# A change to a kernel

A Trainium2 kernel in raw Bass. Each change is traced through the code before it is run; then its result is given, and at the end why.

## The inputs

From the reference program:

~~~python
D_MODEL = 1024
BATCH = 1
SEQ = 2048
DEPTH = 1
CTX_LEN = 256
GRID_W = 64
CONV_WIDTH = 512
HGRN_WIDTH = 512
MIX_WIDTH = CONV_WIDTH + HGRN_WIDTH
HGRN_HEAD_DIM = 128
HGRN_HEADS = HGRN_WIDTH // HGRN_HEAD_DIM
CONV_K = 31
CONV_PAD = (CONV_K - 1) // 2
CHUNK = 64
N_EXPERTS = 16
EXPERT_FF = D_MODEL
CAPACITY_FACTOR = 2
N_MOD = 6
EPS = 1e-6
OFF_CONV_A = 0
OFF_CONV_B = OFF_CONV_A + CONV_WIDTH
OFF_Q = OFF_CONV_B + CONV_WIDTH
OFF_I = OFF_Q + HGRN_WIDTH
OFF_FF = OFF_I + HGRN_WIDTH
OFF_FB = OFF_FF + HGRN_WIDTH
OFF_G = OFF_FB + HGRN_WIDTH
IN_COLS = OFF_G + HGRN_WIDTH
kernel_name = 'hymba_conformer_hgrn2_ecmoe_dit'
_drawn_inputs = setup_inputs
def setup_inputs(seed: int = 0) -> dict:
    key = jax.random.key(seed)
    ks = jax.random.split(key, 21)
    f32 = jnp.float32
    def nrm(k, shape, scale):
        return jax.random.normal(k, shape, f32) * scale
    return {
        'x': nrm(ks[0], (BATCH, SEQ, D_MODEL), 1.0),
        'c': nrm(ks[1], (BATCH, D_MODEL), 1.0),
        'ctx': nrm(ks[2], (BATCH, CTX_LEN, D_MODEL), 1.0),
        'c_ctx': nrm(ks[3], (D_MODEL,), 1.0),
        'ada_w': nrm(ks[4], (DEPTH, D_MODEL, N_MOD * D_MODEL), D_MODEL ** -0.5),
        'ada_b': nrm(ks[5], (DEPTH, N_MOD * D_MODEL), 0.02),
        'norm1_g': 1.0 + nrm(ks[6], (DEPTH, D_MODEL), 0.02),
        'w_in': nrm(ks[7], (DEPTH, D_MODEL, IN_COLS), D_MODEL ** -0.5),
        'conv_taps': nrm(ks[8], (DEPTH, CONV_K, CONV_WIDTH), CONV_K ** -0.5),
        'conv_bias': nrm(ks[9], (DEPTH, CONV_WIDTH), 0.02),
        'conv_ln_g': 1.0 + nrm(ks[10], (DEPTH, CONV_WIDTH), 0.02),
        'conv_ln_b': nrm(ks[11], (DEPTH, CONV_WIDTH), 0.02),
        'hgrn_lb_logits': nrm(ks[12], (DEPTH + 1, 2, HGRN_WIDTH), 0.5),
        'hgrn_norm_g': 1.0 + nrm(ks[13], (DEPTH, HGRN_WIDTH), 0.02),
        'w_out': nrm(ks[14], (DEPTH, MIX_WIDTH, D_MODEL), MIX_WIDTH ** -0.5),
        'norm2_g': 1.0 + nrm(ks[15], (DEPTH, D_MODEL), 0.02),
        'router_w': nrm(ks[16], (DEPTH, D_MODEL, N_EXPERTS), D_MODEL ** -0.5),
        'w_gate': nrm(ks[17], (DEPTH, N_EXPERTS, D_MODEL, EXPERT_FF), D_MODEL ** -0.5),
        'w_up': nrm(ks[18], (DEPTH, N_EXPERTS, D_MODEL, EXPERT_FF), D_MODEL ** -0.5),
        'w_down': nrm(ks[19], (DEPTH, N_EXPERTS, EXPERT_FF, D_MODEL), EXPERT_FF ** -0.5),
        'final_g': 1.0 + nrm(ks[20], (D_MODEL,), 0.02),
    }
def setup_inputs(seed=0):
    import zlib
    import numpy as np
    out = dict(_drawn_inputs(seed))
    spreads = {}
    factors = {'ctx': 6.908,
     'c_ctx': 5.569,
     'norm1_g': 2.703,
     'conv_bias': 16.882,
     'conv_ln_g': 34.736,
     'conv_ln_b': 38.463,
     'hgrn_norm_g': 13.742,
     'final_g': 8.747,
     'norm2_g': 8.0}
    for name, (base, spread) in spreads.items():
        noise = np.random.default_rng([zlib.crc32(name.encode()), seed]).standard_normal(out[name].shape)
        drawn = base * np.exp(spread * noise) if base else spread * noise
        out[name] = __import__('jax').numpy.asarray(drawn.astype(out[name].dtype))
    for name, factor in factors.items():
        out[name] = (out[name] * factor).astype(out[name].dtype)
    return out
~~~

## The kernel

This version passes the check below. Parts that the changes do not touch are left out, as marked.

~~~python
from contextlib import ExitStack
import concourse.bass as bass
from concourse import mybir
F32 = mybir.dt.float32
BF16 = mybir.dt.bfloat16
I32 = mybir.dt.int32
U32 = mybir.dt.uint32
ACT = mybir.ActivationFunctionType
ALU = mybir.AluOpType
AX = mybir.AxisListType
P = 128
D = 1024
KD = D // P
T = 2048
TC = 256
NT = T // P
SEG = 512
# ... lines 18 to 25 left out
CH = 32
NE = 16
CAP = 2 * T // NE
EPS = 1e-6
COL_A, COL_B, COL_Q, COL_I, COL_FF, COL_FB, COL_G = [512 * j for j in range(7)]
ROWW = D + NE
NOT_A_SLOT = 1000.0
class Mem:
    def __init__(self, nc, ctx, side=None):
        self.nc, self.ctx, self.side = nc, ctx, side
    def sb(self, name, shape, dt=F32):
        return self.ctx.enter_context(self.nc.sbuf_tensor(name, shape, dt, side=self.side))
    def ps(self, name, shape, dt=F32):
        return self.ctx.enter_context(self.nc.psum_tensor(name, shape, dt))
    def sem(self, name):
        return self.nc.alloc_semaphore(name)
    def sems(self, name, n):
        return [self.sem(f"{name}{i}") for i in range(n)]
def wait(engine, sem, value):
    if not (isinstance(value, int) and value <= 0):
        engine.wait_ge(sem, value)
# ... lines 47 to 57 left out
def modulate_stage(nc, K, I, scr, CW_):
    NCH = 4
# ... lines 60 to 62 left out
    with nc.cleanup_on_exit(), ExitStack() as ctx:
# ... lines 64 to 76 left out
        junk = m.sb("junk", [P, D], BF16)
# ... lines 78 to 84 left out
        c_in, col_in, adab_in, ada_in, x_in = (m.sem("c_in"), m.sem("col_in"), m.sem("adab_in"), m.sems("ada_in", NCH + 2),
                                               m.sems("x_in", len(groups)))
        c_th, c_sil, c_mix, row_out = m.sem("c_th"), m.sem("c_sil"), m.sem("c_mix"), m.sem("row_out")
        mod_ps, mod_sb, modc_ps, modc_sb = m.sem("mod_ps"), m.sem("mod_sb"), m.sem("modc_ps"), m.sem("modc_sb")
        a1_ok, ss_ok, std_ok, rstd_ok, xn_ok = m.sem("a1_ok"), m.sem("ss_ok"), m.sem("std_ok"), m.sem("rstd_ok"), m.sem("xn_ok")
        tp_ps, hf_ok, hi_ok, lod_ok, lop_ok = (m.sem("tp_ps"), m.sem("hf_ok"), m.sem("hi_ok"), m.sem("lod_ok"),
# ... lines 91 to 113 left out
        with nc.Block() as block:
# ... lines 115 to 153 left out
            def _(act):
# ... lines 155 to 160 left out
                def square(g, j):
# ... lines 162 to 168 left out
                    if j == n - 1:
                        act.wait_ge(ss_ok, t0 + n)
                        act.wait_ge(K["const_ok"], K["n_const"])
                        nc.scalar.activation(ss[:, g, 0:n], ss[:, g, 0:n], ACT.Sqrt, bias=K["eps"][:, 0:1],
                                             scale=1.0 / D).then_inc(std_ok, 1)
# ... lines 174 to 177 left out
                for g, (t0, n) in enumerate(groups):
                    s = 0 if g else 1
                    for k in range(KD):
# ... lines 181 to 184 left out
                        nc.scalar.activation(hf[:, q % 4, 0:n * P], pt[q % 4][:, 0:n * P], ACT.Identity,
                                             bias=modc[:, k, s:s + 1], scale=A1[:, k, s:s + 1]).then_inc(hf_ok, 1)
# ... lines 187 to 256 left out
            def _(pe):
# ... lines 258 to 260 left out
                for n in range(NCH):
                    nc.tensor.matmul(pm[n][0:CH], K["ones"][0:1, 0:CH], adab[0:1, n, :], start=True, stop=False,
                                     skip_group_check=True)
# ... lines 264 to 270 left out
                def columns(q):
# ... lines 272 to 313 left out
        self.st = m.sb("wst", [P, 4, KD, P])
        self.loaded, self.hi_ok, self.lo_ok = m.sems("cw_in", 4), m.sem("cw_hi"), m.sem("cw_lo")
# ... lines 316 to 327 left out
        self.st = st[:, 0:2]
        self.hi = st[:, 2].rearrange("p k n -> p (k n)").bitcast(BF16).rearrange("p (d k n) -> p d k n", d=2, k=KD)
        self.lo = st[:, 3].rearrange("p k n -> p (k n)").bitcast(BF16).rearrange("p (d k n) -> p d k n", d=2, k=KD)
        self.loaded, self.hi_ok, self.lo_ok = m.sems("hw_in", 2), m.sem("hw_hi"), m.sem("hw_lo")
# ... lines 332 to 340 left out
def conv_stage(nc, K, I, scr, CW_, GW_):
# ... lines 342 to 346 left out
    KIND = [("v", j) for j in range(JV)] + [(what, r) for what in "qg" for r in range(HEADS * NSEG)]
# ... lines 348 to 359 left out
    with nc.cleanup_on_exit(), ExitStack() as ctx:
# ... lines 361 to 391 left out
        sx_ok, ss_ok = m.sem("sx_ok"), m.sem("css_ok")
        mu_ps, xc_ok, sq_ok, va_ps, ln_ok, rs_ok = (m.sem("mu_ps"), m.sem("xc_ok"), m.sem("sq_ok"), m.sem("va_ps"),
# ... lines 394 to 417 left out
        with nc.Block() as block:
# ... lines 419 to 473 left out
            def _(act):
# ... lines 475 to 483 left out
                def job(j):
# ... lines 485 to 490 left out
                    rows = slice(0, 1) if KIND[j][0] == "mod" else slice(0, P)
# ... lines 492 to 520 left out
                for n in range(NSEG):
# ... lines 522 to 541 left out
                    for c in range(NCT):
# ... lines 543 to 547 left out
                        nc.scalar.activation(y[:, q % 2], sl, ACT.Identity, bias=lg[:, 1, c:c + 1],
                                             scale=lg[:, 0, c:c + 1]).then_inc(yh_ok, 1)
# ... lines 550 to 561 left out
            def _(dve):
# ... lines 563 to 568 left out
                def gated(c, n):
                    q = c * NSEG + n
                    dve.wait_ge(b_th, q + 1)
                    nc.vector.scalar_tensor_tensor(u[:, c % 2, n * SEG:(n + 1) * SEG], th[:, q % 2], 1.0, pa[q % 2][:],
                                                   ALU.add, ALU.mult).then_inc(u_ok, 1)
# ... lines 574 to 763 left out
def heads_stage(nc, K, I, scr, GW_):
# ... lines 765 to 772 left out
    READ = [2, 1, 3, 0]
# ... lines 774 to 791 left out
    def X(h, i):
# ... lines 793 to 808 left out
    with nc.cleanup_on_exit(), ExitStack() as ctx:
# ... lines 810 to 816 left out
        of = m.sb("of", [P, NSEG, SEG])
# ... lines 818 to 826 left out
        S = m.sb("S", [P, 2, 2, ST, P])
# ... lines 828 to 839 left out
        pout = K["pout"]
# ... lines 841 to 857 left out
        osq_ok, ms_ps, ln_ok, rs_ok = m.sem("osq_ok"), m.sem("ms_ps"), m.sem("hln_ok"), m.sem("hrs_ok")
# ... lines 859 to 890 left out
        with nc.Block() as block:
# ... lines 892 to 992 left out
            def _(act):
# ... lines 994 to 1036 left out
                def turn(h, i):
                    h, i = at(h, i)
                    p, n = i % 2, size(i)
                    wait(act, kt_ps, U(h, i) + 1)
                    wait(act, u_ps, U(h, i - 1))
                    nc.scalar.activation(KT[:, p, 0:n], pk[:, 0:n], ACT.Copy).then_inc(kt_ok, 1)
# ... lines 1043 to 1106 left out
                def last_inverse_root(j):
                    wait(act, ln_ok, LAST * NSEG + j + 1)
                    nc.scalar.activation(lrs[j], lrs[j], ACT.Exp, scale=-0.5).then_inc(rs_ok, 1)
# ... lines 1110 to 1121 left out
            def _(dve):
# ... lines 1123 to 1157 left out
                def decay_q(h, i):
# ... lines 1159 to 1162 left out
                    wait(dve, ee_ok, X(h, i) + 1)
# ... lines 1164 to 1166 left out
                def decay_q_start(h, i):
# ... lines 1168 to 1171 left out
                    wait(dve, qh_ok, X(h, i) + 1)
                    wait(dve, es_ok, U(h, i) + 1)
                    wait(dve, o_ps, X(h, i - 1))
# ... lines 1175 to 1177 left out
                def mask(h, i):
# ... lines 1179 to 1184 left out
                    wait(dve, at_ps, X(h, i) + 1)
                    wait(dve, o_ps, X(h, i - 1))
# ... lines 1187 to 1190 left out
                def chain(h, i):
                    p = i % 2
                    wait(dve, o_ps, X(h, i - 1))
                    wait(dve, u_ps, U(h, i) + 1)
                    wait(dve, es_ok, U(h, i) + 1)
                    for n, t in enumerate(order(i)):
                        d, b, k = state(i, n)
                        rows = pu[:, t * P:(t + 1) * P]
                        wait(dve, ch_ok, C(h, i) + n)
                        if UNITS[i][1] < 0 and n == 0:
                            nc.vector.tensor_copy(S[:, d, b, k, :], rows).then_inc(ch_ok, 1)
# ... lines 1202 to 1205 left out
                def collect(h, i):
# ... lines 1207 to 1211 left out
                    wait(dve, o_ps, X(h, i) + 1)
                    if first[i]:
                        nc.vector.tensor_copy(sl, po[i % 2][:]).then_inc(o_ok, 1)
                    else:
                        j = READ.index(s)
                        wait(dve, o_ok, X(h, i))
# ... lines 1218 to 1221 left out
                        nc.vector.tensor_tensor(of[:, j], sl, po[i % 2][:], ALU.add).then_inc(o_ok, 1)
# ... lines 1223 to 1259 left out
                def last_pre(j):
                    wait(dve, g_in, 16 * HEADS)
                    wait(dve, ng_ok, HEADS)
                    wait(dve, o_ok, X(LAST, 6 + j) + 1)
                    nc.vector.scalar_tensor_tensor(gT[:, seg(j)], of[:, j], ngh[:, 0:1], gT[:, seg(j)], ALU.mult, ALU.mult)\
                        .then_inc(lp_ok, 1)
                def last_scaled(j):
                    wait(dve, lp_ok, j + 1)
                    wait(dve, rs_ok, LAST * NSEG + j + 1)
                    nc.vector.tensor_tensor(of[:, j], gT[:, seg(j)], lrs[j], ALU.mult).then_inc(hm_ok, 1)
                def last_low(j):
                    wait(dve, hmh_ok, LAST * NSEG + j + 1)
                    nc.vector.tensor_tensor(lml[j], of[:, j], lmh[j], ALU.subtract).then_inc(hml_ok, 1)
                def last_split(w):
                    rows = out_rows(w)
# ... lines 1275 to 1294 left out
            def _(pe):
                def project(h, i, mm):
                    h, i = at(h, i)
                    d, n, t0 = UNITS[i][0], size(i), tok0(i)
                    k = mm // 3
                    if mm == 0:
                        wait(pe, w_lo, h * 2 + d + 1)
                        wait(pe, th_ok, U(h, i - 1))
                    w = (whi, whi, wlo)[mm % 3][:, d, k, :]
                    x = K[("hhi", "hlo", "hhi")[mm % 3]][:, k, t0:t0 + n]
                    ins = nc.tensor.matmul(pj[i % 2][:, 0:n], w, x, start=(mm == 0), stop=(mm == 3 * KD - 1))
                    if mm == 3 * KD - 1:
                        ins.then_inc(pj_ps, 1)
# ... lines 1308 to 1315 left out
                def score(h, i, n):
# ... lines 1317 to 1320 left out
                    if n == 0:
                        wait(pe, qh_ok, X(h, i) + 1)
                        wait(pe, kx_ok, X(h, i) * 3 + 3)
                        wait(pe, at_ok, X(h, i))
# ... lines 1325 to 1344 left out
                def output(h, i, mm):
# ... lines 1346 to 1349 left out
                    if mm == 0:
                        wait(pe, at_ok, X(h, i) + 1)
                        wait(pe, qi_ok, X(h, i) + 1)
                        wait(pe, o_ok, X(h, i - 1))
# ... lines 1354 to 1357 left out
                    else:
# ... lines 1359 to 1361 left out
                        ins = nc.tensor.matmul(po[p][:, t * P:(t + 1) * P], S[:, d, b, k, :], QI[:, p, t * P:(t + 1) * P],
                                               start=False, stop=(n == ST - 1), skip_group_check=True)
# ... lines 1364 to 1369 left out
                for i in range(1, 3):
                    for mm in range(3 * KD):
                        project(0, i, mm)
                transposes(0, 0)
                def one(h, prev, cur, nxt):
                    for i in range(NU):
                        ahead = there(i + 3, prev, cur, nxt)
                        for mm in range(ST):
                            if cur:
                                update(h, i, mm)
                            if ahead:
                                project(h, i + 3, mm)
                        for mm in range(2 * ST):
                            if there(i - 1, prev, cur, nxt):
                                output(h, i - 1, mm)
                            if ahead and mm < ST:
                                project(h, i + 3, ST + mm)
# ... lines 1387 to 1392 left out
                        for n in range(ST * BLK):
                            if ahead:
                                project(h, i + 3, 2 * ST + n)
# ... lines 1396 to 1413 left out
                wait(pe, at_ok, X(LAST, NU))
# ... lines 1415 to 1417 left out
def out_products(nc, K, p, c, ks, last_mx):
    cols = slice(c * SEG, (c + 1) * SEG)
    for k in range(KD)[ks]:
        hi, lo = (K["out_mx"][p][:, part, k, :] if k < KD - 1 else last_mx[:, part] for part in range(2))
        out = K["pout"][p][:, c, :]
# ... lines 1423 to 1426 left out
class Selection:
    NCK = P // NE
    W = T // (P // NE)
    STEPS = 15
    EARLY = 4
    def __init__(self, m):
# ... lines 1433 to 1438 left out
        self.before = m.sb("before", [P, P], BF16)
# ... lines 1440 to 1443 left out
        self.x1_out, self.row_out = m.sems("x1_out", 2), m.sems("orow_out", 2)
# ... lines 1445 to 1449 left out
    def second_gate(self, nc, pe, K, part):
        for i in part:
            n, k = divmod(i, KD)
            row = K["pout"][0][0:1, n, :]
# ... lines 1454 to 1459 left out
    def constants(self, nc, pool, K):
        nc.gpsimd.iota(self.apart[:], [[0, self.NCK], [1, NE]], base=P, channel_multiplier=-1).then_inc(self.cst, 1)
# ... lines 1462 to 1464 left out
        pool.wait_ge(self.same_ok, 2)
        nc.gpsimd.affine_select(out=self.before[:], in_=self.same[:], compare_op=ALU.is_ge, fill=0.0, base=-1,
                                pattern=[[1, P]], channel_multiplier=-1).then_inc(self.cst, 1)
    def same_expert(self, nc, dve):
        dve.wait_ge(self.cst, 1)
        nc.vector.tensor_scalar(self.apart[:], self.apart[:], NE - 1, None, ALU.bitwise_and).then_inc(self.same_ok, 1)
        dve.wait_ge(self.same_ok, 1)
        nc.vector.tensor_scalar(self.same[:], self.apart[:], 0.0, None, ALU.is_equal).then_inc(self.same_ok, 1)
def outproj_stage(nc, K, I, scr, SEL):
    with nc.cleanup_on_exit(), ExitStack() as ctx:
# ... lines 1475 to 1480 stand in the diff
        n2r = m.sb("n2r", [P, D])
        xt = m.sb("xt", [P, 2, D])
        mx = K["out_mx"]
        t1 = m.sb("t1", [P, 2, D])
        x1 = m.sb("x1", [P, 2, D])
        junk = m.sb("ojunk", [P, D])
        st = m.sb("st", [P, 2, 4])
        h2 = m.sb("h2", [P, 2, D])
        row32 = m.sb("row", [P, 2, ROWW], I32)
        row = row32[:].bitcast(BF16)
        prob = row32[:, :, D:ROWW].bitcast(F32)
        h2T = m.sb("h2T", [P, D])
        nm = m.sb("nm", [P, 2, 4])
        pe_ = m.sb("pexp", [P, 2, NE])
        pout = K["pout"]
        ptp = m.ps("ptp", [P, 2, SEG])
        ppr = m.ps("ppr", [P, SEG])
# ... lines 1498 to 1503 stand in the diff
        out_ps, t1_ok, x1_ok, ss_ok, sd_ok, rs_ok, hn_ok, h2_ok = (
            m.sems("oo_ps", 2), m.sems("ot1", 2), m.sems("ox1", 2), m.sems("oss", 2), m.sems("osd", 2),
            m.sems("ors", 2), m.sems("ohn", 2), m.sems("oh2", 2))
        hi_ok, lo_ok, tp_ps, tp_ok, lg_ps, mx_ok, ex_ok, ri_ok, pr_ok = (
# ... lines 1508 to 1513 stand in the diff
            def two(i):
                step(i * 2 + 2, 0, i + 1, (True, True, True))
                step(i * 2 + 3, 1, i + 1, (True, True, True))
            step(0, 0, 0, (True, False, False))
            step(1, 1, 0, (True, True, False))
            peeled(engine, NT // 2 - 2, two)
            step(NT - 2, 0, NT // 2 - 1, (True, True, True))
            last(engine, NT // 2 - 1)
        def tile_rows(ap, t):
            return ap[bass.ds(t * P, P), :]
        with nc.Block() as block:
            @block.sync
            def _(sp):
                def load_mixed(t, p, n):
                    wait(sp, out_ps[p], n)
                    sp.dma_start(mx[p][:, :, 0:KD - 1], scr["mixed"][bass.ds(t, 1), :, :, 0:KD - 1, :]
                                 .rearrange("t p a c j -> (t p) a c j")).then_inc(m_in[p], 16)
                def load_x(t, p, n):
                    wait(sp, x1_ok[p], n)
                    sp.dma_start(xt[:, p], tile_rows(I["x"][0], t)).then_inc(x_in[p], 16)
                def store_x1(t, p, n):
                    wait(sp, x1_ok[p], n + 1)
                    sp.dma_start(tile_rows(scr["y"], t), x1[:, p]).then_inc(x1_out[p], 16)
                def store_row(t, p, n):
                    wait(sp, pr_ok[p], n + 1)
                    wait(sp, lo_ok[p], n + 1)
                    sp.dma_start(tile_rows(scr["rows"], t), row32[:, p]).then_inc(row_out[p], 16)
                for t in range(2):
                    load_x(t, t, 0)
                def two(i):
                    for p in range(2):
# ... lines 1545 to 1548 left out
                        if not (isinstance(i, int) and i == 0):
# ... lines 1550 to 1558 left out
                    store_row(NT - 2 + p, p, NT // 2 - 1)
            @block.gpsimd
            def _(pool):
                nc.gpsimd.memset(rw[:, :, NE:CH], 0.0).then_inc(rz_ok, 1)
                SEL.constants(nc, pool, K)
            @block.scalar
            def _(act):
                nc.scalar.activation(whi[:, 6:8], K["out_st"][:, 6:8], ACT.Copy).then_inc(w_hi, 1)
                for j, r in enumerate((0, 2, 1)):
                    act.dma_start(mrow[:, j], scr["modrows"][2 * r:2 * r + 2, :].rearrange("a n -> (a n)")
# ... lines 1569 to 1574 stand in the diff
                    wait(act, ss_ok[p], n + 1)
                    nc.scalar.activation(st[:, p, 1:2], st[:, p, 0:1], ACT.Sqrt, bias=K["eps"][:, 0:1], scale=1.0 / D)\
                        .then_inc(sd_ok[p], 1)
                def cast(p, n):
                    wait(act, h2_ok[p], n + 1)
                    wait(act, row_out[p], n * 16)
                    nc.scalar.activation(row[:, p, 0:D], h2[:, p], ACT.Copy).then_inc(hi_ok[p], 1)
                def turn(p, n):
                    wait(act, tp_ps[p], n + 1)
                    wait(act, lt_ps[1 - p], n + p)
                    nc.scalar.activation(h2T[:], ptp[:].rearrange("p a j -> p (a j)"), ACT.Copy).then_inc(tp_ok[p], 1)
                def partial(p, n):
                    wait(act, lt_ps[p], n + 1)
# ... lines 1588 to 1594 stand in the diff
                        turn(p, n - 1)
                        partial(p, n - 1)
                        route(p, n - 1)
                    if have[1]:
# ... lines 1599 to 1617 stand in the diff
                for w in range(2, 4):
                    ks = slice(2 * w, 2 * w + 2)
                    wait(dve, w_hi, w - 2)
                    nc.vector.tensor_tensor(wlo[:, ks], K["out_st"][:, ks], whi[:, ks], ALU.subtract).then_inc(w_lo, 1)
                SEL.same_expert(nc, dve)
                nc.vector.tensor_reduce(pick[:], K["ident"][:].rearrange("p (g e) -> p e g", e=CH)[:, 0:NE, :], AX.X, ALU.add)\
                    .then_inc(pick_ok, 1)
                wait(dve, g_in, 16)
                def scales():
# ... lines 1627 to 1635 stand in the diff
                    wait(dve, t1_ok[p], n + 1)
                    wait(dve, x1_out[p], n * 16)
                    wait(dve, ss_ok[p], n)
                    nc.vector.tensor_tensor(x1[:, p], xt[:, p], t1[:, p], ALU.add).then_inc(x1_ok[p], 1)
                def front(t, p, n):
                    wait(dve, sd_ok[p], n + 1)
# ... lines 1642 to 1648 stand in the diff
                    nc.vector.tensor_tensor(h2[:, p], h2[:, p], mrow[:, 2], ALU.add).then_inc(h2_ok[p], 1)
                def low(p, n):
                    wait(dve, hi_ok[p], n + 1)
# ... lines 1652 to 1663 stand in the diff
                    if have[0]:
# ... lines 1665 to 1689 stand in the diff
                    if c == 0:
                        wait(pe, m_in[p], n * 16)
                        wait(pe, t1_ok[p], n)
                    if start and p == 0:
                        if c == 0:
                            for other in range(2):
                                out_products(nc, K, 1, other, slice(2, 4), mine)
                        for w in range(2, 4):
                            wait(pe, w_lo, w - 1)
                            last = out_products(nc, K, p, c, slice(2 * w, 2 * w + 2), mine)
                    else:
# ... lines 1701 to 1729 stand in the diff
                    if have[0]:
                        project(t, p, n, 0)
                    if have[2]:
                        turn(p, n - 1)
                        project(t, p, n, 1, slice(0, 4))
                        logits(p, n - 1)
                        project(t, p, n, 1, slice(4, KD))
# ... lines 1737 to 1755 stand in the diff
                wait(pe, zp_ok, NT)
                for p in range(2):
                    last = nc.tensor.transpose(ppr[:, p * P:(p + 1) * P], SEL.Z[:, p], K["ident"][:])
                last.then_inc(pt_ps, 1)
class ExpertWeights:
    FH = SEG
    NB = 6
    NS = 3
    HALVES = 2 * NB
    HEAD_START = 6
    HALF_OF = [0, 0, 1, 1, 0, 1]
    def __init__(self, m, I):
        self.mats = [I["w_gate"], I["w_up"], I["w_gate"], I["w_up"], I["w_down"], I["w_down"]]
        self.st = m.sb("mwst", [P, self.NS, KD, self.FH])
        self.hi = m.sb("mwhi", [P, self.NB, KD, self.FH], BF16)
        self.lo = m.sb("mwlo", [P, self.NB, KD, self.FH], BF16)
        self.loaded, self.hi_ok, self.lo_ok = m.sems("mw_in", self.NS), m.sem("mw_hi"), m.sems("mw_lo", self.NS)
    def load(self, sp, e, b):
        src = self.mats[b][0, bass.ds(e, 1), :, :].rearrange("e (k p) n -> p (e k) n", p=P)
        c = self.HALF_OF[b] * self.FH
        sp.dma_start(self.st[:, b % self.NS], src[:, :, c:c + self.FH]).then_inc(self.loaded[b % self.NS], 16)
    def first_low(self, nc, pool, r):
        b, ks = self.half(r)
        pool.wait_ge(self.hi_ok, r + 1)
        nc.gpsimd.tensor_tensor(self.lo[:, b, ks], self.st[:, b, ks], self.hi[:, b, ks], ALU.subtract).then_inc(self.lo_ok[b], 1)
    def half(self, r):
        return r // 2, slice(r % 2 * KD // 2, (r % 2 + 1) * KD // 2)
def list_rows(nc, dve, K, e0, e1, done, before):
    R, hv, pcol = K["R"][:, e0:e1], K["hi"][:, e0:e1], K["pcol"][:, 0:1]
    tv = K["tcol"][:].rearrange("p c h -> p (c h)").unsqueeze(1).broadcast_to([P, e1 - e0, NT])
# ... lines 1786 to 1790 left out
def topk_stage(nc, K, I, scr, EW, SEL):
    NCK, W, STEPS = SEL.NCK, SEL.W, SEL.STEPS
    with nc.cleanup_on_exit(), ExitStack() as ctx:
        m = Mem(nc, ctx)
        pr, onesw, same, before = SEL.pr, SEL.onesw, SEL.same, SEL.before
# ... lines 1796 to 1807 left out
        sT = near.sb("sT", [P, NE, NCK, 2])
# ... lines 1809 to 1817 left out
        with nc.Block() as block:
            @block.scalar
            def _(act):
                for r in range(EW.HEAD_START):
                    b, ks = EW.half(r)
                    act.wait_ge(EW.loaded[b], 16)
                    nc.scalar.activation(EW.hi[:, b, ks], EW.st[:, b, ks], ACT.Copy).then_inc(EW.hi_ok, 1)
                for n in range(2):
                    act.wait_ge(g_ps, n + 1)
                    nc.scalar.activation(grow[:, n], K["pout"][0][0:1, n, :], ACT.Copy).then_inc(g_sb, 1)
            @block.sync
            def _(sp):
                for i in range(2):
                    sp.wait_ge(SEL.x1_out[i], 16 * NT // 2)
# ... lines 1832 to 1835 left out
                sp.dma_start(scr["modrows"][6:8, :].rearrange("(a n) e -> a n e", a=1), grow[:]).then_inc(g_out, 16)
# ... lines 1837 to 1846 left out
            def _(dve):
                nc.vector.memset(acc[:, 0, 3:4], 0.0).then_inc(t_ok, 1)
                for b in range(STEPS):
# ... lines 1850 to 1854 left out
                    for j in range(3):
# ... lines 1856 to 1858 left out
                        nc.vector.tensor_scalar(tmp[:, j], pr[:], cand[:, p, j:j + 1], None, ALU.is_ge, ALU.add,
                                                accum_out=cnt3[:, p, j:j + 1]).then_inc(cnt_ok, 1)
# ... lines 1861 to 1864 left out
                    nc.vector.tensor_reduce(acc[:, 1 - p, 3:4], acc[:, p], AX.X, ALU.max).then_inc(t_ok, 1)
                thr = acc[:, STEPS % 2, 3:4]
                dve.wait_ge(t_ok, STEPS + 1)
                nc.vector.tensor_scalar(gt[:], pr[:], thr, None, ALU.is_gt, ALU.add, accum_out=cnt[:, 0:1])\
                    .then_inc(fin, 1)
                nc.vector.tensor_scalar(eq[:], pr[:], thr, None, ALU.is_equal, ALU.add, accum_out=cnt[:, 1:2])\
# ... lines 1871 to 1916 left out
def moe_stage(nc, K, I, scr, EW, out):
    NB, NS, HALVES, HEAD_START = EW.NB, EW.NS, EW.HALVES, EW.HEAD_START
    wst, whi, wlo, w_in, w_hi, w_lo = EW.st, EW.hi, EW.lo, EW.loaded, EW.hi_ok, EW.lo_ok
    with nc.cleanup_on_exit(), ExitStack() as ctx:
        m = Mem(nc, ctx)
        rows32 = m.sb("mrows", [P, 2, ROWW], I32)
        rows = rows32[:].bitcast(BF16)
# ... lines 1924 to 1949 left out
        oh0_ok, ls_ok = m.sem("oh0_ok"), m.sem("ls_ok")
        oh_ok, id_ps, idf_ok, id_ok, idc_ok, gt_ok = (m.sem("oh_ok"), m.sem("id_ps"), m.sem("idf_ok"), m.sem("id_ok"),
                                                      m.sem("idc_ok"), m.sem("gt_ok"))
        got, tx_ps, tx_ok, xt_in = m.sem("got"), m.sem("tx_ps"), m.sems("tx_ok", 2), m.sem("xt_in")
# ... lines 1954 to 1957 left out
        fg_in, yt_in, yt_sq, yt_sd, yt_rs, yt_ok, yt_out = (m.sem("fg_in"), m.sems("yt_in", 4), m.sem("yt_sq"), m.sem("yt_sd"),
# ... lines 1959 to 1966 left out
        junk = wlo[:, 0:2].rearrange("p b k n -> p (b k n)").bitcast(F32)
# ... lines 1968 to 1970 left out
        def experts(engine, prep, body, last=None):
# ... lines 1972 to 1974 left out
        with nc.Block() as block:
            @block.sync
            def _(sp):
# ... lines 1978 to 1997 left out
                def row_group(g):
                    for t in range(4 * g, 4 * g + 4):
                        sp.dma_start(row_tile(t), scr["y"][t * P:(t + 1) * P, :]).then_inc(yt_in[g], 16)
# ... lines 2001 to 2059 left out
            def _(act):
                def turn(j):
                    wait(act, tx_ps, 2 * j + 1)
                    nc.scalar.activation(xhi[:, 4 * j:4 * j + 4, :], ptx[0][:], ACT.Copy).then_inc(tx_ok[0], 1)
# ... lines 2064 to 2074 left out
                def hidden(e, j, nxt):
# ... lines 2076 to 2080 left out
                    nc.scalar.activation(thb[:, j % 2], pgu[j % 2][:, 0, :], ACT.Tanh, scale=0.5).then_inc(mth_ok, 1)
# ... lines 2082 to 2086 left out
                def row_squares(n):
# ... lines 2088 to 2093 left out
                    nc.scalar.activation(junk[:, 0:D], row_tile(t), ACT.Square, scale=D ** -0.5,
                                         accum_out=msq[:, t:t + 1]).then_inc(yt_sq, 1)
# ... lines 2096 to 2099 left out
                def gathered_squares(q):
# ... lines 2101 to 2104 left out
                    nc.scalar.activation(junk[:, D:D + SEG], ygat[:, s, c * SEG:(c + 1) * SEG], ACT.Square, scale=D ** -0.5,
                                         accum_out=msq[:, NT + q:NT + q + 1]).then_inc(yg_sq, 1)
                def gathered_deviation(s):
                    wait(act, yg_ms, s + 1)
                    nc.scalar.activation(rst[:, NT + s:NT + s + 1], msq[:, NT + 2 * s:NT + 2 * s + 1], ACT.Sqrt,
                                         bias=K["eps"][:, 0:1]).then_inc(yg_sd, 1)
# ... lines 2111 to 2130 left out
            def _(dve):
# ... lines 2132 to 2146 left out
                def numbers(e):
# ... lines 2148 to 2155 left out
                def turn(j):
                    wait(dve, tx_ps, 2 * j + 2)
                    nc.vector.tensor_copy(xlo[:, 4 * j:4 * j + 4, :], ptx[1][:]).then_inc(tx_ok[1], 1)
# ... lines 2159 to 2197 left out
                def gathered(q):
                    s, c = q // 2, q % 2
                    half = ygat[:, s, c * SEG:(c + 1) * SEG]
                    wait(dve, yg_in, 32)
                    wait(dve, y_ok, LAST * 4 + q + 1)
                    nc.vector.tensor_tensor(half, half, ysb[:, s, c * SEG:(c + 1) * SEG], ALU.add).then_inc(yg_ok, 1)
# ... lines 2204 to 2251 left out
            def _(pe):
# ... lines 2253 to 2265 left out
                def turn(j):
                    wait(pe, got, 32)
                    for part in range(2):
                        wait(pe, tx_ok[part], j)
                        for k in range(4):
                            for s in range(2):
                                c = part * D + (4 * j + k) * P
                                last = nc.tensor.transpose(ptx[part][:, k, s * P:(s + 1) * P], rows[:, s, c:c + P],
                                                           K["identb"][:])
                        last.then_inc(tx_ps, 1)
# ... lines 2276 to 2325 left out
def build(nc, I, out, debug=False):
    kind = "ExternalOutput" if debug else "Internal"
    scr = {
        "modrows": nc.dram_tensor("s_modrows", [8, SEG], F32, kind=kind).ap(),
        "q": nc.dram_tensor("s_q", [HEADS, P, T], F32, kind=kind).ap(),
        "g": nc.dram_tensor("s_g", [HEADS, P, T], F32, kind=kind).ap(),
        "v": nc.dram_tensor("s_v", [HEADS, P, TC // P + NT, P], F32, kind=kind).ap(),
        "mixed": nc.dram_tensor("s_mixed", [NT, P, 2, KD, P], BF16, kind=kind).ap(),
        "rows": nc.dram_tensor("s_rows", [T, ROWW], I32, kind=kind).ap(),
        "y": nc.dram_tensor("s_y", [T, D], F32, kind=kind).ap(),
# ... lines 2336 to 2361 left out
            K["pout"] = [Mem(nc, selecting).ps(f"pout{i}", [P, 2, SEG]) for i in range(2)]
# ... lines 2363 to 2400 left out
~~~

## The check

Each version is built for the chip and then run in the instruction-level simulator with its race detector on. The run must end, and the outputs must be finite and agree with the reference within bounds. A version can fail by a data race, a semaphore race, a deadlock, NaN or inf, wrong values, a read of memory that it has not written, or a refusal by the build. The simulator fills memory that was never written with NaN and refuses most reads of bytes that still belong to an earlier tile.

## Change 1, to the kernel above

~~~diff
--- before.py
+++ after.py
@@ -1475,6 +1475,11 @@
         m = Mem(nc, ctx)
         whi, wlo = K["out_hi"], K["out_lo"]
         rw = m.sb("rw", [P, KD, CH])
+        rwA = m.sb("rwA", [P, KD, CH])
+        mcol = m.sb("mcol", [P, 4, KD])
+        shb = m.sb("shb", [P, KD, P])
+        crow = m.sb("crow", [P, NE])
+        lgs = m.sb("lgs", [P, 2, NE])
         pick = m.sb("pick", [P, NE])
         lgT = m.sb("lgT", [P, 2, P])
         mrow = m.sb("mrow", [P, 3, D])
@@ -1498,6 +1503,7 @@
         plgb = m.ps("plg", [P, SEG])
         plg = [plgb[:, 0:NE], ppr[:, 2 * P:2 * P + NE]]
         plgT = [bank[:, 3 * P:4 * P] for bank in (plgb, ppr)]
+        pcr = plgb[:, P:P + NE]
         g_in, s_in, rw_in, w_hi, w_lo = m.sem("og_in"), m.sem("os_in"), m.sem("orw_in"), m.sem("ow_hi"), m.sem("ow_lo")
         sc_ok = m.sem("osc_ok")
         x_in, m_in = m.sems("ox_in", 2), m.sems("om_in", 2)
@@ -1508,6 +1514,9 @@
             m.sems("ohi", 2), m.sems("olo", 2), m.sems("otp", 2), m.sems("otc", 2), m.sems("olg", 2), m.sems("omx", 2),
             m.sems("oex", 2), m.sems("ori", 2), m.sems("opr", 2))
         pt_ps, zp_ok = m.sem("oppt"), m.sem("ozp")
+        mc_in, mc_ok, cr_ps, cr_ok, ls_ok = m.sem("omc_in"), m.sem("omc_ok"), m.sem("ocr_ps"), m.sem("ocr_ok"), m.sems("ols", 2)
+        half_ps, hx_ok, hs_ok, hb_ok = m.sem("ohalf_ps"), m.sem("ohx"), m.sem("ohs"), m.sem("ohb")
+        FH = [slice(c * SEG, (c + 1) * SEG) for c in range(2)]
         pick_ok, rz_ok, lt_ps, lt_ok = m.sem("opick"), m.sem("orz"), m.sems("oltp", 2), m.sems("oltc", 2)
         x1_out, row_out = SEL.x1_out, SEL.row_out
         def steps(engine, step, last):
@@ -1569,6 +1578,11 @@
                                   .partition_broadcast(P)).then_inc(s_in if j else g_in, 16)
                 act.dma_start(n2r[:], I["norm2_g"][0].partition_broadcast(P)).then_inc(s_in, 16)
                 act.dma_start(rw[:, :, 0:NE], I["router_w"][0].rearrange("(k p) e -> p k e", p=P)).then_inc(rw_in, 16)
+                with nc.allow_non_contiguous_dma(reason="three rows of 1024 numbers into columns"):
+                    for j, r in enumerate((2, 1)):
+                        act.dma_start(mcol[:, j], scr["modrows"][2 * r:2 * r + 2, :].rearrange("a n -> (a n)")
+                                      .rearrange("(k p) -> p k", p=P)).then_inc(mc_in, 16)
+                    act.dma_start(mcol[:, 2], I["norm2_g"][0].rearrange("(k p) -> p k", p=P)).then_inc(mc_in, 16)
                 def front(t, p, n):
                     wait(act, x1_ok[p], n + 1)
                     nc.scalar.activation(junk[:], x1[:, p], ACT.Square, accum_out=st[:, p, 0:1]).then_inc(ss_ok[p], 1)
@@ -1588,7 +1602,7 @@
                     nc.scalar.activation(lgT[:, p], plgT[p], ACT.Copy).then_inc(lt_ok[p], 1)
                 def route(p, n):
                     wait(act, mx_ok[p], n + 1)
-                    nc.scalar.activation(pe_[:, p], plg[p], ACT.Exp, bias=nm[:, p, 0:1], accum_out=nm[:, p, 1:2])\
+                    nc.scalar.activation(pe_[:, p], lgs[:, p], ACT.Exp, bias=nm[:, p, 0:1], accum_out=nm[:, p, 1:2])\
                         .then_inc(ex_ok[p], 1)
                 def step(t, p, n, have):
                     if have[2]:
@@ -1599,19 +1613,30 @@
                         cast(1 - p, n - 1 + p)
                     if have[0]:
                         front(t, p, n)
+                def front_halves(p, n):
+                    wait(act, hx_ok, 1)
+                    nc.scalar.activation(junk[:, FH[0]], x1[:, p, FH[0]], ACT.Square, accum_out=st[:, p, 3:4]).then_inc(hs_ok, 1)
+                    wait(act, x1_ok[p], n + 1)
+                    nc.scalar.activation(junk[:, FH[1]], x1[:, p, FH[1]], ACT.Square, accum_out=st[:, p, 0:1])\
+                        .then_inc(ss_ok[p], 1)
+                    wait(act, ss_ok[p], n + 1)
+                    wait(act, hb_ok, 1)
+                    nc.scalar.activation(st[:, p, 1:2], st[:, p, 0:1], ACT.Sqrt, bias=st[:, p, 3:4], scale=1.0 / D)\
+                        .then_inc(sd_ok[p], 1)
                 def last(engine, n):
                     turn(1, n - 1)
                     partial(1, n - 1)
                     cast(0, n)
-                    front(NT - 1, 1, n)
                     turn(0, n)
+                    partial(0, n)
                     route(1, n - 1)
-                    partial(0, n)
+                    route(0, n)
+                    front_halves(1, n)
                     turn(1, n)
-                    route(0, n)
+                    nc.scalar.preload_act_table(ACT.Exp)
                     partial(1, n)
+                    route(1, n)
                     cast(1, n)
-                    route(1, n)
                 steps(act, step, last)
             @block.vector
             def _(dve):
@@ -1627,9 +1652,22 @@
                     wait(dve, s_in, 48)
                     nc.vector.scalar_tensor_tensor(mrow[:, 1], mrow[:, 1], 1.0, n2r[:], ALU.add, ALU.mult).then_inc(sc_ok, 1)
                     wait(dve, sc_ok, 1)
+                    wait(dve, mc_in, 48)
+                    nc.vector.scalar_tensor_tensor(mcol[:, 3], mcol[:, 0], 1.0, mcol[:, 2], ALU.add, ALU.mult).then_inc(mc_ok, 1)
+                    nc.vector.tensor_copy(shb[:], mcol[:, 1].unsqueeze(2).broadcast_to([P, KD, P])).then_inc(mc_ok, 1)
+                    wait(dve, mc_ok, 2)
+                    wait(dve, rw_in, 16)
+                    wait(dve, rz_ok, 1)
+                    nc.vector.tensor_tensor(rwA[:], rw[:], mcol[:, 3].unsqueeze(2).broadcast_to([P, KD, CH]), ALU.mult)\
+                        .then_inc(mc_ok, 1)
+                def shift_logits():
+                    wait(dve, cr_ps, 1)
+                    nc.vector.tensor_copy(crow[:], pcr).then_inc(cr_ok, 1)
+                    wait(dve, cr_ok, 1)
                 def gated(t, p, n):
                     wait(dve, out_ps[p], n + 1)
                     wait(dve, x1_ok[p], n)
+                    wait(dve, tp_ps[p], n)
                     nc.vector.tensor_tensor(t1[:, p], pout[p][:].rearrange("p a j -> p (a j)"), mrow[:, 0], ALU.mult)\
                         .then_inc(t1_ok[p], 1)
                     wait(dve, x_in[p], n * 16 + 16)
@@ -1642,7 +1680,7 @@
                     nc.vector.reciprocal(st[:, p, 2:3], st[:, p, 1:2]).then_inc(rs_ok[p], 1)
                     wait(dve, rs_ok[p], n + 1)
                     wait(dve, x1_ok[p], n + 1)
-                    wait(dve, tp_ps[p], n)
+                    wait(dve, hi_ok[p], n)
                     nc.vector.scalar_tensor_tensor(h2[:, p], x1[:, p], st[:, p, 2:3], mrow[:, 1], ALU.mult, ALU.mult)\
                         .then_inc(hn_ok[p], 1)
                     wait(dve, hn_ok[p], n + 1)
@@ -1652,12 +1690,17 @@
                     nc.vector.tensor_tensor(row[:, p, D:2 * D], h2[:, p], row[:, p, 0:D], ALU.subtract).then_inc(lo_ok[p], 1)
                 def route(t, p, n):
                     wait(dve, lg_ps[p], n + 1)
-                    nc.vector.tensor_reduce(nm[:, p, 0:1], plg[p], AX.X, ALU.max, negate=True).then_inc(mx_ok[p], 1)
+                    wait(dve, rs_ok[p], n + 1)
+                    wait(dve, ex_ok[p], n)
+                    nc.vector.scalar_tensor_tensor(lgs[:, p], plg[p], st[:, p, 2:3], crow[:], ALU.mult, ALU.add).then_inc(ls_ok[p], 1)
+                    wait(dve, ls_ok[p], n + 1)
+                    nc.vector.tensor_reduce(nm[:, p, 0:1], lgs[:, p], AX.X, ALU.max, negate=True).then_inc(mx_ok[p], 1)
                     wait(dve, ex_ok[p], n + 1)
                     nc.vector.reciprocal(nm[:, p, 2:3], nm[:, p, 1:2]).then_inc(ri_ok[p], 1)
                     wait(dve, ri_ok[p], n + 1)
                     nc.vector.tensor_scalar(SEL.Z[:, p, bass.ds(n * NE, NE)], pe_[:, p], nm[:, p, 2:3], None, ALU.mult)\
                         .then_inc(zp_ok, 1)
+                def share(p, n):
                     nc.vector.tensor_scalar(prob[:, p, :], pe_[:, p], nm[:, p, 2:3], None, ALU.mult)\
                         .then_inc(pr_ok[p], 1)
                 def step(t, p, n, have):
@@ -1665,25 +1708,56 @@
                         gated(t, p, n)
                     if isinstance(t, int) and t == 0:
                         scales()
+                    if isinstance(t, int) and t == 1:
+                        shift_logits()
                     if have[2]:
                         route(t - 2, p, n - 1)
+                        share(p, n - 1)
                     if have[1]:
                         low(1 - p, n - 1 + p)
                     if have[0]:
                         front(t, p, n)
+                def gated_half(c, p, n):
+                    if c == 0:
+                        wait(dve, half_ps, 1)
+                        wait(dve, x1_ok[p], n)
+                        wait(dve, tp_ps[p], n)
+                    else:
+                        wait(dve, out_ps[p], n + 1)
+                    nc.vector.tensor_tensor(t1[:, p, FH[c]], pout[p][:, c, :], mrow[:, 0, FH[c]], ALU.mult).then_inc(t1_ok[p], 1)
+                    if c == 0:
+                        wait(dve, x_in[p], n * 16 + 16)
+                        wait(dve, x1_out[p], n * 16)
+                        wait(dve, ss_ok[p], n)
+                    wait(dve, t1_ok[p], n + 1 + c)
+                    nc.vector.tensor_tensor(x1[:, p, FH[c]], xt[:, p, FH[c]], t1[:, p, FH[c]], ALU.add)\
+                        .then_inc(x1_ok[p] if c else hx_ok, 1)
                 def last(engine, n):
                     low(0, n)
-                    gated(NT - 1, 1, n)
+                    gated_half(0, 1, n)
+                    route(NT - 3, 1, n - 1)
+                    share(1, n - 1)
+                    route(NT - 2, 0, n)
+                    wait(dve, hs_ok, 1)
+                    nc.vector.tensor_scalar(st[:, 1, 3:4], st[:, 1, 3:4], 1.0 / D, EPS, ALU.mult, ALU.add).then_inc(hb_ok, 1)
+                    gated_half(1, 1, n)
+                    share(0, n)
                     front(NT - 1, 1, n)
-                    route(NT - 3, 1, n - 1)
-                    route(NT - 2, 0, n)
+                    route(NT - 1, 1, n)
                     low(1, n)
-                    route(NT - 1, 1, n)
+                    share(1, n)
                 steps(dve, step, last)
                 wait(dve, pt_ps, 1)
                 nc.vector.tensor_copy(SEL.pr[:], ppr[:, 0:2 * P]).then_inc(sc_ok, 1)
             @block.tensor
             def _(pe):
+                def shift_products():
+                    wait(pe, rw_in, 16)
+                    wait(pe, mc_ok, 3)
+                    for k in range(KD):
+                        last = nc.tensor.matmul(pcr, shb[:, k, :], rw[:, k, 0:NE], start=(k == 0), stop=(k == KD - 1),
+                                                skip_group_check=True)
+                    last.then_inc(cr_ps, 1)
                 def project(t, p, n, c, ks=slice(0, KD)):
                     start = isinstance(n, int) and n == 0
                     mine = K["last_mx"][:, :, bass.ds(t * P, P)]
@@ -1701,29 +1775,30 @@
                         last = out_products(nc, K, p, c, slice(4, KD) if start else ks, mine)
                     if c == 1 and ks.stop == KD:
                         last.then_inc(out_ps[p], 1)
+                    if c == 0 and isinstance(t, int) and t == NT - 1:
+                        last.then_inc(half_ps, 1)
                 def turn(p, n):
-                    wait(pe, h2_ok[p], n + 1)
+                    wait(pe, x1_ok[p], n + 1)
                     wait(pe, tp_ok[1 - p], n + p)
                     for k in range(KD):
-                        last = nc.tensor.transpose(ptp[:, k // 4, (k % 4) * P:(k % 4 + 1) * P], h2[:, p, k * P:(k + 1) * P],
+                        last = nc.tensor.transpose(ptp[:, k // 4, (k % 4) * P:(k % 4 + 1) * P], x1[:, p, k * P:(k + 1) * P],
                                                    K["ident"][:])
                     last.then_inc(tp_ps[p], 1)
                 def logits(p, n):
                     if isinstance(n, int) and n == 0:
-                        wait(pe, rw_in, 16)
-                        wait(pe, rz_ok, 1)
+                        wait(pe, cr_ok, 1)
                     wait(pe, tp_ok[p], n + 1)
                     wait(pe, lt_ok[p], n)
                     for k in range(KD):
                         g = k % 4 * CH
-                        last = nc.tensor.matmul(plgT[p][g:g + CH], rw[:, k, :], h2T[:, k * P:(k + 1) * P], start=(k < 4),
+                        last = nc.tensor.matmul(plgT[p][g:g + CH], rwA[:, k, :], h2T[:, k * P:(k + 1) * P], start=(k < 4),
                                                 stop=(k >= 4), skip_group_check=True)
                     last.then_inc(lt_ps[p], 1)
                 def gathered(p, n):
                     if isinstance(n, int) and n == 0:
                         wait(pe, pick_ok, 1)
                     wait(pe, lt_ok[p], n + 1)
-                    wait(pe, ex_ok[p], n)
+                    wait(pe, ls_ok[p], n)
                     nc.tensor.matmul(plg[p], lgT[:, p], pick[:], start=True, stop=True, skip_group_check=True)\
                         .then_inc(lg_ps[p], 1)
                 def step(t, p, n, have):
@@ -1737,19 +1812,23 @@
                         gathered(p, n - 1)
                     elif have[0]:
                         project(t, p, n, 1)
+                        if t == 0:
+                            shift_products()
                 def last(engine, n):
                     project(NT - 1, 1, n, 0)
                     turn(1, n - 1)
-                    project(NT - 1, 1, n, 1, slice(0, 4))
+                    project(NT - 1, 1, n, 1, slice(0, 2))
                     logits(1, n - 1)
-                    project(NT - 1, 1, n, 1, slice(4, KD))
+                    turn(0, n)
+                    project(NT - 1, 1, n, 1, slice(2, 4))
                     gathered(1, n - 1)
-                    turn(0, n)
+                    logits(0, n)
+                    project(NT - 1, 1, n, 1, slice(4, 6))
+                    gathered(0, n)
+                    project(NT - 1, 1, n, 1, slice(6, KD))
                     wait(pe, t1_ok[0], n + 1)
                     SEL.second_gate(nc, pe, K, range(SEL.EARLY))
-                    logits(0, n)
                     turn(1, n)
-                    gathered(0, n)
                     logits(1, n)
                     gathered(1, n)
                 steps(pe, step, last)
~~~

### Trace

1. Hunks in order.
- New SBUF tiles `rwA`, `mcol`, `shb`, `crow`, `lgs`. `pcr` is `plgb` columns 128 to 143. There are ten new semaphores and `FH`.
- ACT: three DMAs into `mcol`. `route` reads `lgs`. `front_halves` is added, `last` is reordered, and a table preload appears.
- DVE: `scales` builds `mcol[:,3]`, `shb` and `rwA`. `shift_logits` is added. `gated` gains a `tp_ps` wait, and `front` swaps `tp_ps` for `hi_ok`. `route` writes `lgs`, `share` is split off, `gated_half` is added, `last` is reordered.
- PE: `shift_products` is added, `half_ps` is raised, `turn` transposes `x1`, `logits` uses `rwA`, `gathered` waits on `ls_ok`, `last` is reordered.

2. Is the algebra kept? The old h2 is x1·rstd·A + shift, with A = (1+scale)·n2. `mrow` loads rows r = 0, 2, 1, so slot 1 is scale (r=2) and slot 2 is shift (r=1). `mcol` loads r = 2 into column set 0 and r = 1 into set 1. `mcol[:,3]` = (1+scale)·norm2_g and `rwA` = rw·A by channel. The index `(k p) -> p k` matches `rw` and the transposed blocks k·P. `pcr` sums shift·rw over p and k, equal on all 128 partitions because `shb` repeats the column. `lgs` = plg·rstd + crow. This equals the old logits up to fp32 rounding.

3. Who writes the new buffers before their first read? `mcol` sets 0 to 2 come from three DMAs, 48 in all, and the DVE waits `mc_in` 48, the full sum. `mc_ok` reaches 2 before `rwA`, which also waits `rw_in` 16 and `rz_ok` 1, so the zero columns exist. PE waits `mc_ok` 3 before reading `shb`, and its `rw[:, k, 0:NE]` needs only `rw_in`. `crow` is written after `cr_ps` and the DVE waits `cr_ok`. PE first reads `rwA` after `cr_ok`, which follows `mc_ok` 3. All are covered.

4. Does startup deadlock? DVE step 0 runs `gated(0)` on `out_ps[0]`, which PE raises in `project(t, p, n, 1)` ahead of `shift_products()`. DVE then runs `scales`, giving `mc_ok` 3, and PE raises `cr_ps`. DVE step 1 waits `out_ps[1]`, raised after that, then `cr_ps`. PE reaches `logits` with n = 0 in step 2, by which time `cr_ok` follows. No cycle.

5. Could `pcr` collide in its bank? `plgb` also holds `plg[0]` (0 to 15) and `plgT[0]` (384 to 511). The first `start` there clears only bits, and no other group is open. The DVE copy finishes before `cr_ok`, which PE awaits before writing the bank again. That closes it.

6. Steady PSUM traffic: `plg[p]` is now read by one DVE instruction with one PSUM input, which is legal. Can `logits(p,n)` write that bank while the DVE reads `plg[p]` of n−1? `logits` waits `tp_ok[p]` n+1, raised by ACT `turn(p,n)`, which follows ACT `route(p,n-1)`, which waits `mx_ok[p]`, which follows `ls_ok`. In `last`, `turn(0,n)` follows `route(0,n-1)` of the step before, and `turn(1,n)` follows `route(1,n-1)`. `gathered` waits `ls_ok[p]` n. Each logits group completes its k = 0 to 7 before `gathered` clears bits, so the sums survive.

7. x1 now has PE as reader. `gated` waits `tp_ps[p]` n, `x1_out`, and `ss_ok` before the add. PE `turn(p,n-1)` in step t follows only `project(...,0)`, so the DVE wait is satisfiable before `out_ps`. h2 no longer goes to PE; its readers are `cast` (`hi_ok[p]` n) and DVE `low`, which is covered by the DVE's own wait on `rs_ok[p]` n+1 in `front`, raised by a later DVE instruction than `low`. Closed.

8. rstd lifetime: `route(t-2,p,n-1)` reads `st[:,p,2:3]` before `front(t,p,n)` rewrites it in the same DVE step. In `last`, route(1,6) precedes front(1,7), and route(0,7) follows front(0,7). `lgs` reuse waits `ex_ok[p]` n, the Exp that read it.

9. The end with n = 7. PE raises `half_ps` only at t = 15, c = 0. `gated_half(0)` reads `pout[1][:,0]`, one 2 KiB bank, while PE fills `pout[1][:,1]`, another bank. It waits `tp_ps[1]` 7, given by `turn(1,6)`. `t1_ok[1]` goes 7, 8, 9; the waits are 8 then 9, and PE's wait on it (7) lies behind. `x1_ok[1]` rises once, with the second half.
Does `x1_ok[1]` = 8 also cover the first half? The first add raised `hx_ok`, ACT squared and raised `hs_ok`, and DVE waited `hs_ok` before the second half. The store and the transposes are therefore ordered after both halves.

10. Variance of that tile: half 0 goes into `st[:,1,3]`, which DVE scales by 1/D and adds EPS, raising `hb_ok`. ACT's Sqrt is scale·half1 + that bias, after `ss_ok[1]` 8 and `hb_ok`. Column 3 has no other printed user. The junk halves are disjoint, and earlier junk writes were followed by an ACT wait on `ss_ok`. Values are right.

11. Cycle check over `last`.
- PE: project c0; turn(1,6); logits(1,6); turn(0,7) needs `tp_ok[1]` 7 from ACT's first item; gathered(1,6) needs `lt_ok[1]` 7 from ACT's second; logits(0,7) needs `tp_ok[0]` 8.
- ACT: cast(0,7) needs `h2_ok[0]` 8, raised in DVE step 14; turn(0,7) needs `lt_ps[1]` 7; partial(0,7) needs logits(0,7); then route(1,6) needs `mx_ok`, fed by gathered(1,6).
- DVE: low(0,7), half 0, route(1,6), route(0,7) fed by gathered(0,7), then `hs_ok`.
- ACT reaches front_halves after route(0,7) and `hx_ok` is already there. PE's slice 6 to 8 raises `out_ps[1]` 8; half 1, Sqrt and front(1,7) follow. PE turn(1,7) needs `x1_ok[1]` 8 and `tp_ok[0]` 8.
- ACT then does turn, partial, route, and cast last; DVE does route(1,7) before low(1,7), so neither order blocks the other.

12. The row tile: does `share` write `prob` while an older store still reads it? `low(p,n)` precedes `share(p,n)` everywhere (low(1,6) in step 14, low(1,7) before share(1,7)), and it follows a cast that waited `row_out`. `pe_` is rewritten only after a later DVE `mx_ok`, behind the earlier `share`. `store_row` waits `pr_ok` and `lo_ok`, both still raised once per tile. Closed.

13. `zp_ok` still totals 16. The final transposes into `ppr` follow all reads of `plg[1]` and `plgT[1]`. `second_gate` writes `pout[0]` after `t1_ok[0]` 8. The project slices 0–2, 2–4, 4–6, 6–8 cover k once each, and `out_ps` fires only at stop KD.

14. Build: SBUF growth is 1024 + 128 + 4096 + 64 + 128 = 5440 bytes per partition; the total and the semaphore count lie in left-out lines. The Trainium skill does not say how `preload_act_table` behaves; it sits after the Sqrt and before Copy and Exp, so values do not depend on it. The three strided DMAs stand inside an allowance.

15. Forecast: a pass. The riskiest new access is the early write of `x1[:,1]` half 0 against PE's transposes of tile 13, closed by `wait(dve, tp_ps[p], n)` in `gated_half`. What remains is unseen space and rounding at the selection threshold.

Verdict before the run: it passes the check (chance of passing: 85 in 100).

### Result

The version passed the check.

## Why change 1 passed

A near version failed with a data race:

~~~text
PsumBankConflict: PSUM bank conflict (core 0): PE WRITE(plg) and the earlier DVE READ(plg) both use PSUM bank 7, partitions 0-31, and nothing orders them: the earlier instruction is DVE instruction #1087 and engine PE is only synchronized with DVE instructions through #1086.
Prior Instruction I-9748 : DVE TensorCopy wait:S[ocr_ps]>=1 out=[dt.float32@crow_set:[[16, 128], [1, 16]]] in=[dt.float32@plg_set+128:[[512, 128], [1, 16]]]  update:S[ocr_ok]++1
[cut]
~~~

From that version to this one:

~~~diff
--- before.py
+++ after.py
@@ -1786,4 +1786,6 @@
                     last.then_inc(tp_ps[p], 1)
                 def logits(p, n):
+                    if isinstance(n, int) and n == 0:
+                        wait(pe, cr_ok, 1)
                     wait(pe, tp_ok[p], n + 1)
                     wait(pe, lt_ok[p], n)
~~~

The place most easily broken is PSUM bank 7, held by `plgb`. The change puts `pcr = plgb[:, P:P + NE]` in the bank where `plgT[0]` and `plg[0]` already live. `shift_logits` reads `pcr` on DVE with `nc.vector.tensor_copy(crow[:], pcr).then_inc(cr_ok, 1)`, and PE's first `logits(0, 0)` writes `plgT[0]`, other columns of the same bank.

The rule, from the PSUM skill page and the message alike, is that two engines on one bank and quadrant must be ordered, whatever columns they touch.

Here the order comes from `wait(pe, cr_ok, 1)` in `logits` when n is 0. The DVE's own `wait(dve, cr_ok, 1)` guards only `crow`; it holds nothing on PE.

The near version lacks the two lines in `logits`. Its message names a PE write of `plg` against DVE instruction #1087, the TensorCopy of `crow`, with PE synchronized only through #1086. The write is likely the first logits matmul, though the printed part does not identify it. With the lines restored, PE cannot enter the bank until the copy has completed. Later writes to the bank follow in PE's program order, and `gathered` waits on `ls_ok` for the reads of `plg[p]`.

On a chip. No chip run of this version is shown, and a pass in the simulator leaves that open.

The trace in hindsight. The forecast was right. Step 5 decided it: "The DVE copy finishes before `cr_ok`, which PE awaits before writing the bank again" rests on the wait that the near version lacks.



Step 14 left the space total and semaphore count to left-out lines and took the effect of `preload_act_table` without a source; the pass settles that the build accepts all three, and that rounding at the selection threshold stays within bounds. Step 15 named the early `x1` write as the riskiest access; that one is closed too, but the near failure shows the shared bank was the place one missing wait breaks.

To carry over. When a new one-time PSUM result is placed in spare columns of a bank that another engine's loop also uses, check that the first later writer of that bank, in any columns, waits on the completion of the result's reader.
